# A change to a kernel

A Trainium2 kernel in raw Bass. Each change is traced through the code before it is run; then its result is given, and at the end why.

## The inputs

From the reference program:

~~~python
D_MODEL = 1024
BATCH = 1
SEQ = 1024
DEPTH = 1
N_META = 16
BLOCK = 128
META_PAD = BLOCK - N_META
CONV_CH = 256
CONV_K = 31
POOL_CH = 256
POOL_WINDOWS = (2, 4, 8, 16)
POOL_GROUPS = 4
POOL_GC = POOL_CH // POOL_GROUPS
POOL_OUT = D_MODEL // POOL_GROUPS
ATT_HEADS = 4
HEAD_DIM = 128
ATT_W = ATT_HEADS * HEAD_DIM
N_BRANCH = 3
D_IN = 2 * CONV_CH + POOL_CH + 3 * ATT_W + N_BRANCH * D_MODEL
D_FF = 3 * D_MODEL
FFN_K = 3
EPS = 1e-6
kernel_name = "hybrid_conv_pool_stickbreak_gated"
_drawn_inputs = setup_inputs
def setup_inputs(seed: int = 0) -> dict:
    key = jax.random.key(seed)
    ks = jax.random.split(key, 24)
    L = DEPTH
    return {
        "x": jax.random.normal(ks[0], (BATCH, SEQ, D_MODEL), jnp.float32),
        "meta": jax.random.normal(ks[1], (N_META, D_MODEL), jnp.float32),
        "norm1": 1.0 + 0.02 * jax.random.normal(ks[2], (L, D_MODEL), jnp.float32),
        "w_in": _w(ks[3], (L, D_MODEL, D_IN), D_MODEL),
        "conv_dw_w": _w(ks[4], (L, CONV_K, CONV_CH), CONV_K),
        "conv_dw_b": 0.02 * jax.random.normal(ks[5], (L, CONV_CH), jnp.float32),
        "conv_ln_g": 1.0 + 0.02 * jax.random.normal(ks[6], (L, CONV_CH), jnp.float32),
        "conv_ln_b": 0.02 * jax.random.normal(ks[7], (L, CONV_CH), jnp.float32),
        "w_conv_out": _w(ks[8], (L, CONV_CH, D_MODEL), CONV_CH),
        "b_conv_out": 0.02 * jax.random.normal(ks[9], (L, D_MODEL), jnp.float32),
        "w_pool_grp": _w(ks[10], (L, POOL_GROUPS, POOL_GC, POOL_OUT), POOL_GC),
        "pool_scale": 1.0 + 0.02 * jax.random.normal(ks[11], (L, D_MODEL), jnp.float32),
        "w_attn_out": _w(ks[12], (L, ATT_W, D_MODEL), ATT_W),
        "w_o": _w(ks[13], (L, D_MODEL, D_MODEL), D_MODEL),
        "norm2": 1.0 + 0.02 * jax.random.normal(ks[14], (L, D_MODEL), jnp.float32),
        "w_up": _w(ks[15], (L, D_MODEL, 2 * D_FF), D_MODEL),
        "ffn_dw_w": _w(ks[16], (L, FFN_K, 2 * D_FF), FFN_K),
        "ffn_dw_b": 0.02 * jax.random.normal(ks[17], (L, 2 * D_FF), jnp.float32),
        "w_down": _w(ks[18], (L, D_FF, D_MODEL), D_FF),
        "final_norm": 1.0 + 0.02 * jax.random.normal(ks[19], (D_MODEL,), jnp.float32),
    }
def setup_inputs(seed=0):
    import zlib
    import numpy as np
    out = dict(_drawn_inputs(seed))
    spreads = {}
    factors = {'norm1': 3.889,
     'conv_dw_b': 23.767,
     'conv_ln_g': 60.136,
     'conv_ln_b': 64.0,
     'b_conv_out': 46.184,
     'pool_scale': 6.392,
     'norm2': 13.122,
     'ffn_dw_b': 12.816,
     'final_norm': 8.053}
    for name, (base, spread) in spreads.items():
        noise = np.random.default_rng([zlib.crc32(name.encode()), seed]).standard_normal(out[name].shape)
        drawn = base * np.exp(spread * noise) if base else spread * noise
        out[name] = __import__('jax').numpy.asarray(drawn.astype(out[name].dtype))
    for name, factor in factors.items():
        out[name] = (out[name] * factor).astype(out[name].dtype)
    return out
~~~

## The kernel

This version passes the check below. Parts that the changes do not touch are left out, as marked.

~~~python
import concourse.bass as bass
from concourse import mybir
from contextlib import ExitStack
def hybrid_trunk_kernel(nc, x, meta, norm1, w_in, conv_dw_w, conv_dw_b, conv_ln_g, conv_ln_b, w_conv_out,
                        b_conv_out, w_pool_grp, pool_scale, w_attn_out, w_o, norm2, w_up, ffn_dw_w,
                        ffn_dw_b, w_down, final_norm, out):
    f32, f32r = mybir.dt.float32, mybir.dt.float32r
    ALU, ACT = mybir.AluOpType, mybir.ActivationFunctionType
    COPY = ACT.Copy
    P = 128
    SEQ, DM = x.shape[1], x.shape[2]
    NMETA = meta.shape[0]
    T = NMETA + SEQ
    KC = DM // P
    NT = -(-T // P)
    TP = NT * P
    REST = T - (NT - 1) * P
    TAPS, CONV = conv_dw_w.shape[1], conv_dw_w.shape[2]
    CC = CONV // P
    GRPS, GC, GOUT = w_pool_grp.shape[1:]
    POOLC = GRPS * GC
    WINDOWS = (2, 4, 8, 16)
    ATTW = w_attn_out.shape[1]
    DH = P
    HEADS = ATTW // DH
    FF = w_down.shape[1]
    FC = FF // P
    FTAPS = ffn_dw_w.shape[1]
    EPS = 1e-6
    SCALE = float(DH) ** -0.5
    COL_POOL = 2 * CONV
    COL_Q = COL_POOL + POOLC
    COL_K, COL_V, COL_GATE = COL_Q + ATTW, COL_Q + 2 * ATTW, COL_Q + 3 * ATTW
    GROUPS = [(i, 3) for i in range(0, NT, 3)]
    THIRD = [(i * P, min(ni * P, T - i * P)) for i, ni in GROUPS]
    NU = len(THIRD)
    TW = THIRD[0][1]
    QW = T // 4
    TILES = [(i, n) for i in range(T // QW) for n in reversed(range((QW * (i + 1) - 2) // P + 1))]
    LAST = [n == 0 for _, n in TILES]
    FIRST = [k == 0 or TILES[k - 1][0] != TILES[k][0] for k in range(len(TILES))]
    MASKED = [P * n + P - 1 >= QW * i for i, n in TILES]
    NS = len(TILES)
    STEPS = NS * HEADS
    MASKED_Z = -1e30
    FILL_STEPS = NS - 3
    VGROUPS = [(i, 3) for i in reversed(range(0, NT, 3))]
    C_N1, C_N2, C_BC, C_PS = 0, KC, 2 * KC, 3 * KC
    C_CB = 4 * KC
    C_LG, C_LB = C_CB + CC, C_CB + 2 * CC
    C_CW = C_CB + 3 * CC
    C_FW = C_CW + TAPS * CC
    C_FB = C_FW + FTAPS * 2 * FC
    NCOL = C_FB + 2 * FC
    SLOT_Q0 = 2 * CC
    SLOT_ATT = SLOT_Q0 + 3
    SLOT_MIX = SLOT_ATT + 3 * (HEADS - 1) + POOLC // P
    SLOT_OUT = SLOT_MIX + 4 * KC
    SLOT_FFN = SLOT_OUT + KC
    HALF_SLOTS = 6 + KC // 2
    SLOT_END = SLOT_FFN + 2 * FC + FC // 3 * (KC // 2)
    UNIT_Q0 = NU * SLOT_Q0
    UNIT_ATT = UNIT_Q0 + 3 * NU
    UNIT_MIX = UNIT_ATT + NU * HEADS + NU * (SLOT_MIX - SLOT_ATT)
    UNIT_OUT = UNIT_MIX + 2 * NU * 3 * KC
    UNIT_FFN = UNIT_OUT + NU * KC
    HALF_UP, HALF_DOWN = 6 * NU, NU * KC
    HALF_UNITS = HALF_UP + HALF_DOWN
    DVE_MIX = UNIT_MIX
    DVE_FFN = DVE_MIX + 3 * NU * KC
    ACT_OUT = 3 * NU * KC
    ACT_FFN = ACT_OUT + NU * KC
    OUT_ORDER = [(m, tt) for tt in range(NU) for m in (0, 1)] + \
                [(m, tt) for m in range(2, KC - 2) for tt in range(NU)] + \
                [(m, tt) for tt in range(NU) for m in (KC - 2, KC - 1)]
    TAIL = NU * (KC - 2)
    EARLY = KC // 2
    MIX_HI = [(1, 2, 4), (3, 5, 8), (6, 7, 9)]
    def slot_att(h, j):
        return SLOT_ATT + 3 * h + j
    def unit_att(h):
        return UNIT_ATT + (4 * NU) * h
# ... lines 83 to 97 left out
    def fillers(h):
        return 3 * NU if h < HEADS - 1 else NU * (POOLC // P)
    def fill_bound(h, idx):
        return -(-KC * fillers(h) * min(idx, FILL_STEPS) // FILL_STEPS)
    def fill_ended(h, idx):
        return range(fill_bound(h, idx - 1) // KC, fill_bound(h, idx) // KC) if idx >= 1 else range(0)
    def split_pieces(t, lag, parts):
        due = []
        for h in range(HEADS):
            for idx in range(NS):
                for f in fill_ended(h, idx):
                    piece = t - (h * NS + idx + lag)
                    if f % NU == NU - 1 and 0 <= piece < parts:
                        due.append((slot_att(h, f // NU) + 2, piece))
        return due
    B = 4
    ctx = ExitStack()
    with ctx:
        base = [-(-nc.sbuf_base // 32) * 32]
        def place(name, shape, dtype, at):
            return nc.alloc_sbuf_tensor_at(name, shape, dtype, offset=at)
        def take(name, shape, dtype=f32):
            n = B
            for s in shape[1:]:
                n *= s
            at = base[0]
            base[0] += -(-n // 32) * 32
            return place(name, shape, dtype, at)
# ... lines 126 to 136 left out
        HN = base[0]
        hn_hi = take("hn_hi", [P, KC, T], f32r)
        hn_lo = take("hn_lo", [P, KC, T], f32r)
        ATT = base[0]
        att_hi = take("att_hi", [P, HEADS, T], f32r)
        att_lo = take("att_lo", [P, HEADS, T], f32r)
        R = base[0]
        U, UP = T * B, TP * B
        assert R + 20 * T * B <= nc.sbuf_usable_end, (R, nc.sbuf_usable_end)
        xn = place("xn", [P, NT, DM], f32, R)
        QK = 2 * U + 2 * UP
# ... lines 148 to 151 left out
        R_VT = R + 2 * QK
        vt = place("vt", [P, TP], f32, R_VT)
        R_V = R_VT + UP
        v_hi = place("v_hi", [P, NT, DH], f32r, R_V)
        v_lo = place("v_lo", [P, NT, DH], f32r, R_V + UP)
        R_TMP = R_V + 2 * UP
        W = -(-QW * B // 32) * 32
# ... lines 159 to 170 left out
        R_CV = R_TMP + 16 * W
        cv = place("cv", [P, CC, T], f32, R_CV)
        R_PB = R_CV + CC * U
        LEFT = WINDOWS[-1]
# ... lines 175 to 183 left out
        R_MIX = R + 11 * U + KC * P * B
# ... lines 185 to 200 left out
        UW = -(-(FTAPS - 1 + T) // 8) * 8
# ... lines 202 to 205 left out
        RING = 6
# ... lines 207 to 210 left out
        psum = ctx.enter_context(nc.psum_tensor("psum", [P, 8, 512], f32))
        PZ, PU, PO = [3, 4], [5, 6], 7
        def sem(name):
            return ctx.enter_context(nc.semaphore(name))
# ... lines 215 to 307 left out
        def unit_bank(j):
            return j % NU
# ... lines 310 to 312 left out
            def load(n, src, dst, again=0):
                if not (isinstance(n, int) and n < 2):
                    e.wait_ge(w_lo_done, n - 1)
                e.dma_start(dst, src).then_inc(raw_in[again], 16)
            def at_col(value):
                if isinstance(value, int):
                    return value
                return e.snap(value)
            def w_tile(w, col, width=P):
                return w[0].rearrange("(k p) n -> p k n", p=P)[:, :, bass.ds(col, width)]
            def full(s):
                return raw[s][:, :, :]
# ... lines 325 to 349 left out
            def load_gate(c, br):
                col = at_col(c * P + (COL_GATE + br * DM))
                e.wait_ge(w_lo_done, c * 4 + (SLOT_MIX + br - 1))
                e.dma_start(full(br % 2), w_tile(w_in, col)).then_inc(raw_in[br % 2], 16)
# ... lines 354 to 376 left out
            def load_up(n, j):
                for s in range(2):
                    col = at_col(j * P + s * FF)
                    load(n + s, w_tile(w_up, col), full(s), s)
            def load_half(n, j0, chunks):
                for i in range(chunks):
                    load_up(n + 2 * i, j0 + (1 + i))
                row = at_col(j0 * P)
                for m in range(KC // 2):
                    load(n + (2 * chunks + m),
                         w_down[0, bass.ds(row, 3 * P), m * 2 * P:(m + 1) * 2 * P].rearrange("(k p) n -> p k n", p=P),
                         raw[m % 2][:, 0:6, :].rearrange("p (k m) n -> p k (m n)", k=3), m % 2)
# ... lines 389 to 403 left out
        def _(e):
            def split_lo(n):
                s = n % 2
                e.wait_ge(w_hi_done, n + 1)
                e.tensor_tensor(wl[s][:, :, :], raw[s][:, :, :], wh[s][:, :, :].bitcast(f32), ALU.subtract)\
                    .then_inc(w_lo_done, 1)
            def split_lo_at(s, n, tiles=KC):
                e.wait_ge(w_hi_done, n + 1)
                e.tensor_tensor(wl[s][:, 0:tiles, :], raw[s][:, 0:tiles, :], wh[s][:, 0:tiles, :].bitcast(f32),
                                ALU.subtract).then_inc(w_lo_done, 1)
# ... lines 414 to 430 left out
            split_lo(1)
            e.wait_ge(xt_done, KC * len(GROUPS))
            for s in range(2):
                e.memset(k_hi[s][:, T:TP].bitcast(f32), 0.0).then_inc(kv_pads_set, 1)
# ... lines 435 to 438 left out
            def mask_z(t):
                i, n = TILES[t % NS]
                if MASKED[t % NS]:
                    e.wait_ge(z_copied, t + 1)
                    e.affine_select(out=zs[t % 3][:, :], in_=zs[t % 3][:, :], compare_op=ALU.is_gt, fill=MASKED_Z,
                                    base=QW * i - P * n, pattern=[[1, QW]], channel_multiplier=-1)\
                        .then_inc(z_masked, 1)
            PIECES = ((0, 3), (3, 6), (6, KC))
            def lo_pieces(t):
                for n, piece in split_pieces(t, 2, len(PIECES)):
                    s, (k0, k1) = n % 2, PIECES[piece]
                    e.wait_ge(w_hi_done, n + 1)
                    ins = e.tensor_tensor(wl[s][:, k0:k1, :], raw[s][:, k0:k1, :], wh[s][:, k0:k1, :].bitcast(f32),
                                          ALU.subtract)
                    if piece == len(PIECES) - 1:
                        ins.then_inc(w_lo_done, 1)
# ... lines 455 to 475 left out
            def splits_of_chunk(c):
                n = SLOT_MIX + c * 4
                split_lo_at(0, n + 2)
                split_lo_at(1, n + 3, HEADS + CC + 1)
                split_lo_at(0, n + 4)
# ... lines 481 to 491 left out
                split_lo(SLOT_OUT + m)
            for q, (c0, cn) in enumerate(THIRD):
                for k in range(2, KC):
                    p_ = (KC - 2) * q + k - 2
                    e.wait_ge(rstd2_done, q + 1)
                    if p_ >= 3:
                        e.wait_ge(hn2_done, (p_ - 3) // (KC - 2) * KC + 2 + (p_ - 3) % (KC - 2) + 1)
                    e.tensor_tensor(scaled[2 + p_ % 3][:, 0:cn], h2[:, k, c0:c0 + cn], rstd2[:, c0:c0 + cn], ALU.mult)\
                        .then_inc(scaled_pool, 1)
                if q == 0:
                    split_lo(SLOT_FFN)
                    split_lo(SLOT_FFN + 1)
            split_lo(SLOT_FFN + 2)
            split_lo(SLOT_FFN + 3)
            def split_half(n, chunks, tail=0):
                for i in range(2 * chunks - 2):
                    split_lo_at(i % 2, n + i)
                for m in range(KC // 2):
                    split_lo_at(m % 2, n + (2 * chunks - 2 + m), 6)
                for i in range(2 - tail):
                    split_lo_at(i % 2, n + (2 * chunks - 2 + KC // 2 + i))
            with e.Fori(0, FC // 6 - 1) as it:
                for half in range(2):
                    split_half(it * (2 * HALF_SLOTS) + (SLOT_FFN + 4 + half * HALF_SLOTS), 3)
            n = SLOT_FFN + 4 + (FC // 6 - 1) * 2 * HALF_SLOTS
            split_half(n, 3)
            split_half(n + HALF_SLOTS, 2, tail=2)
        @block.scalar
        def _(e):
            raw_count = [0, 0]
            def split_hi(n, tiles=KC, dmas=1):
                s = n % 2
                raw_count[s] += 16 * dmas
                e.wait_ge(raw_in[s], raw_count[s])
                if n >= 2:
                    e.wait_ge(unit_done, slot_left(n - 2))
                e.activation(wh[s][:, 0:tiles, :], raw[s][:, 0:tiles, :], COPY).then_inc(w_hi_done, 1)
            def split_hi_at(s, left, raw_value, tiles=KC):
                e.wait_ge(raw_in[s], raw_value)
                e.wait_ge(unit_done, left)
                e.activation(wh[s][:, 0:tiles, :], raw[s][:, 0:tiles, :], COPY).then_inc(w_hi_done, 1)
            e.preload_act_table_set("sqrt_and_others")
            def rows_in(slot, at, count, src):
                e.dma_start(rows[at:at + count, slot, :], src).then_inc(params_in, 16)
            n_params = 0
            for at, p in ((C_N1, norm1), (C_N2, norm2), (C_BC, b_conv_out), (C_PS, pool_scale)):
                rows_in(0, at, KC, p[0].rearrange("(k p) -> k p", p=P))
                n_params += 1
            for at, p in ((C_CB, conv_dw_b), (C_LG, conv_ln_g), (C_LB, conv_ln_b)):
                rows_in(0, at, CC, p[0].rearrange("(k p) -> k p", p=P))
                n_params += 1
            rows_in(0, C_CW, TAPS * CC, conv_dw_w[0].rearrange("t (k p) -> (t k) p", p=P))
            fw = ffn_dw_w[0].rearrange("t (k p) -> (t k) p", p=P)
            rows_in(1, 0, P, fw[0:P, :])
            rows_in(2, 0, FTAPS * 2 * FC - P, fw[P:FTAPS * 2 * FC, :])
            rows_in(2, FTAPS * 2 * FC - P, 2 * FC, ffn_dw_b[0].rearrange("(k p) -> k p", p=P))
            def hn_hi_group(g, ks=range(KC)):
                c0, cn = THIRD[g]
                for k in ks:
                    n = g * KC + k
                    if n == 0:
                        e.wait_ge(cols_set, 1)
                    e.wait_ge(xt_done, n + 1)
                    e.activation(hn_hi[:, k, c0:c0 + cn], psum[:, 3 + n % 4, 0:cn], COPY,
                                 scale=cols[:, C_N1 + k:C_N1 + k + 1]).then_inc(hn_hi_done, 1)
            def token_stats(g):
                i0, ni = GROUPS[g]
                e.wait_ge(x_in[g], (48, 16, 32)[g])
                for i in range(i0, i0 + ni):
                    r = P if i < NT - 1 else REST
                    if i == 0:
                        e.wait_ge(ident_set, 4)
                    if i >= 2:
                        e.wait_ge(x_ss, i - 1)
                    e.activation(junk[i % 2][0:r, :], xn[0:r, i, :], ACT.Square, accum_out=stat[0:r, i:i + 1])\
                        .then_inc(x_ss, 1)
                e.wait_ge(x_ms, g + 1)
                e.activation(stat[:, NT + i0:NT + i0 + ni], stat[:, NT + i0:NT + i0 + ni], ACT.Sqrt)\
                    .then_inc(x_std, 1)
            token_stats(0)
            split_hi(0)
            hn_hi_group(0, range(0, KC // 2))
            split_hi(1)
            hn_hi_group(0, range(KC // 2, KC))
            token_stats(1)
            hn_hi_group(1)
            token_stats(2)
            def conv_gate(c, tt):
                t0, tw = THIRD[tt]
                n = NU * c + tt
                e.wait_ge(unit_done, 2 * n + 2)
                if n >= 2:
                    e.wait_ge(dve_freed, 2 * (n - 1))
                e.activation(sig[n % 2][:, 0:tw], psum[:, unit_bank(2 * n + 1), 0:tw], ACT.Sigmoid)\
                    .then_inc(sig_done, 1)
            conv_gate(0, 0)
            hn_hi_group(2)
            for c in range(CC):
                for tt in range(0 if c else 1, NU):
                    if tt == NU - 1:
                        split_hi(2 * c + 2)
                    conv_gate(c, tt)
                split_hi(2 * c + 3)
            def qk_hi(u, dst, tt, scale):
                t0, tw = THIRD[tt]
                e.wait_ge(unit_done, u + 1)
                e.activation(dst[:, t0:t0 + tw], psum[:, unit_bank(u), 0:tw], COPY, scale=scale)\
                    .then_inc(evac_hi, 1)
            seen_masks = [0]
            def log_of(t):
                b_ = soft[t % 2]
                e.wait_ge(z_copied, t + 1)
                if MASKED[t % NS]:
                    seen_masks[0] += 1
                    e.wait_ge(z_masked, seen_masks[0])
                if t >= 2:
                    e.wait_ge(sp_done, t - 1)
                e.activation(b_[:, :], zs[t % 3][:, :], ACT.Abs).then_inc(abs_done, 1)
                e.wait_ge(abs_done, t + 1)
                e.activation(b_[:, :], b_[:, :], ACT.Exp, scale=-1.0).then_inc(exp_done, 1)
                e.wait_ge(exp_done, t + 1)
                e.activation(b_[:, :], b_[:, :], ACT.Ln, bias=1.0).then_inc(log_done, 1)
            def copy_z(t):
                e.wait_ge(z_done, t + 1)
                if t >= 3:
                    e.wait_ge(logit_done, t - 2)
                e.activation(zs[t % 3][:, :], psum[:, PZ[t % 2], 0:QW], COPY).then_inc(z_copied, 1)
            for j in range(2):
                for tt in range(NU):
                    if j == 1:
                        qk_hi(UNIT_Q0 + NU * j + tt, k_hi[0], tt, 1.0)
                split_hi(SLOT_Q0 + j + 2)
            e.preload_act_table_set("natural_log_exp_and_others")
            for tt in range(NU):
                qk_hi(UNIT_Q0 + 2 * NU + tt, q_hi[0], tt, SCALE)
                if tt >= 1:
                    copy_z(tt - 1)
                    log_of(tt - 1)
            def v_hi_group(h, g):
                u = unit_att(h) + g
                i0, ni = VGROUPS[g]
                e.wait_ge(unit_done, u + 1)
                e.activation(v_hi[:, i0:i0 + ni, :],
                             psum[:, unit_bank(u), 0:ni * P].rearrange("p (n d) -> p n d", d=DH), COPY)\
                    .then_inc(evac_hi, 1)
            def hi_pieces(t):
                for n, piece in split_pieces(t, 0, 2):
                    s, half = n % 2, KC // 2
                    if piece == 0:
                        raw_count[s] += 16
                        e.wait_ge(raw_in[s], raw_count[s])
                        e.wait_ge(unit_done, slot_left(n - 2))
                    ks = slice(piece * half, (piece + 1) * half)
                    ins = e.activation(wh[s][:, ks, :], raw[s][:, ks, :], COPY)
                    if piece == 1:
                        ins.then_inc(w_hi_done, 1)
# ... lines 648 to 675 left out
            RAW_MIX = list(raw_count)
            def gate_evac(c, j):
                t0, tw = THIRD[j % NU]
                u = c * (6 * NU) + (UNIT_MIX + j)
                e.wait_ge(unit_done, u + 1)
                e.activation(gate[:, j // NU, t0:t0 + tw], psum[:, unit_bank(j), 0:tw], ACT.Sigmoid)\
                    .then_inc(act_freed, 1)
# ... lines 683 to 698 left out
            def load_branch_tiles(c):
                e.wait_ge(w_lo_done, c * 4 + (SLOT_MIX + 2))
                for k, kn, w in ((0, HEADS, w_attn_out), (HEADS, CC, w_conv_out)):
                    e.dma_start(raw[1][:, k:k + kn, :],
                                w[0].rearrange("(k p) n -> p k n", p=P)[:, :, bass.ds(c * P, P)])\
                        .then_inc(raw_in[1], 16)
# ... lines 705 to 732 left out
            def mix_gates(c):
                load_branch_tiles(c)
                e.wait_ge(mix_done, c * NU)
                for j in range(3 * NU):
                    gate_evac(c, j)
                    if j % NU == NU - 1:
                        splits_mix(c, j // NU)
# ... lines 740 to 744 left out
            def mix_hi_part(k0, k1, tt):
                t0, tw = THIRD[tt]
                e.activation(mix_hi[:, k0:k1, t0:t0 + tw], mixed[:, k0:k1, t0:t0 + tw], COPY).then_inc(mix_hi_done, 1)
            def mix_hi_last(tt):
                e.wait_ge(mix_done, NU * (KC - 1) + tt + 1)
                mix_hi_part(KC - 1, KC, tt)
# ... lines 751 to 762 left out
            def h2_copy(i):
                m, (t0, tw) = OUT_ORDER[i][0], THIRD[OUT_ORDER[i][1]]
                e.wait_ge(unit_done, UNIT_OUT + i + 1)
                e.activation(h2[:, m, t0:t0 + tw], psum[:, unit_bank(i), 0:tw], COPY).then_inc(act_freed, 1)
            def square_h(m):
                e.wait_ge(res_done, OUT_ORDER.index((m, NU - 1)) + 1)
                if m >= 2:
                    e.wait_ge(ssum_done, m - 1)
                e.activation((sq_sum if m == 0 else sq_h)[:, :], h2[:, m, :], ACT.Square).then_inc(sqh_done, 1)
            def square_tail(tt):
                t0, tw = THIRD[tt]
                for b_ in range(2):
                    e.wait_ge(res_done, TAIL + 2 * tt + b_ + 1)
                    if tt == 0 and b_ == 0:
                        e.wait_ge(ssum_done, KC - 3)
                    e.activation((sq_h, sq_last)[b_][:, t0:t0 + tw], h2[:, KC - 2 + b_, t0:t0 + tw], ACT.Square)\
                        .then_inc(sqh_done, 1)
            def std2(q):
                c0, cn = THIRD[q]
                e.wait_ge(ss2_done, q + 1)
                e.activation(rstd2[:, c0:c0 + cn], psum[:, PO, 0:cn], ACT.Sqrt, scale=1.0 / DM, bias=eps[:, :])\
                    .then_inc(std2_done, 1)
            def hn2_hi(q, ks):
                c0, cn = THIRD[q]
                for k in ks:
                    if k < 2:
                        e.wait_ge(scaled_done, 2 * q + k + 1)
                        src = scaled[k]
                    else:
                        p_ = (KC - 2) * q + k - 2
                        e.wait_ge(scaled_pool, p_ + 1)
                        src = scaled[2 + p_ % 3]
                    e.activation(hn_hi[:, k, c0:c0 + cn], src[:, 0:cn], COPY,
                                 scale=cols[:, C_N2 + k:C_N2 + k + 1]).then_inc(hn2_hi_done, 1)
# ... lines 797 to 828 left out
            RAW_FFN = list(raw_count)
            def up_third(e6, which, tt, w2, bb):
                t0, tw = THIRD[tt]
                bank = psum[:, NU * which + tt, 0:tw]
                e.activation(up[which][:, FTAPS - 1 + t0:FTAPS - 1 + t0 + tw], bank, COPY)
                e.activation(acc[2 * (e6 % 2) + which][:, t0:t0 + tw], bank, ACT.Identity, scale=w2, bias=bb)\
                    .then_inc(act_freed, 1)
            def up_tile(ch, e6, which, u):
                j = ch + which * FC
                tile_n = 2 * ch + which
                if not isinstance(ch, int) or tile_n >= 2:
                    e.wait_ge(conv_done, tile_n - 1)
                if (not isinstance(ch, int) or ch >= 2) and which == 0:
                    e.wait_ge(g_done, ch - 1)
                w2 = cols[:, bass.ds(j + (C_FW + (FTAPS - 1) * 2 * FC), 1)]
                bb = cols[:, bass.ds(j + C_FB, 1)]
                for tt in range(NU):
                    e.wait_ge(unit_done, u + (tt + 1))
                    up_third(e6, which, tt, w2, bb)
            def gelu_and_hi(ch, e6):
                g = acc[2 * (e6 % 2)]
                e.wait_ge(conv_done, 2 * ch + 1)
                e.activation(g[:, :], g[:, :], ACT.Gelu_apprx_tanh).then_inc(gelu_done, 1)
                e.wait_ge(prod_done, ch + 1)
                e.activation(g_hi[:, e6 % RING, :], acc[2 * (e6 % 2) + 1][:, :], COPY).then_inc(g_hi_done, 1)
# ... lines 854 to 860 left out
                        up_tile(it6 + e6, e6, which, u0 + NU * (2 * i + which))
                        s = 2 * i + which
                        split_hi_at(which, u0 + NU * (s + 1), r0[which] + 16 * (s // 2 + 1),
                                    KC if s + 2 < 2 * chunks else 6)
                    gelu_and_hi(it6 + e6, e6)
                for m in range(KC // 2):
                    s = 2 * chunks + m
                    if last and m >= KC // 2 - 2:
                        break
                    tiles = 6 if s + 2 < count else KC
                    split_hi_at(s % 2, u0 + (2 * NU * chunks + 2 * NU * (m + 1)), r0[s % 2] + 16 * (s // 2 + 1), tiles)
            for u in range(2 * NU):
                which, j = u % 2, (u % 2) * FC
                if u == 2 * NU - 1:
                    split_hi_at(0, slot_left(SLOT_FFN), RAW_FFN[0] + 16)
                e.wait_ge(unit_done, UNIT_FFN + u + 1)
                at = j + C_FW + (FTAPS - 1) * 2 * FC
                up_third(0, which, u // 2, cols[:, at:at + 1], cols[:, C_FB + j:C_FB + j + 1])
            split_hi_at(1, slot_left(SLOT_FFN + 1), RAW_FFN[1] + 16)
            gelu_and_hi(0, 0)
            with e.Fori(0, FC // 6 - 1) as it:
                for half in range(2):
                    half_body(it * 6, half, 3, it)
            it = FC // 6 - 1
            half_body(it * 6, 0, 3, it)
            half_body(it * 6, 1, 2, it, last=True)
            e.preload_act_table_set("sqrt_and_others")
            def std_out(i):
                e.wait_ge(mso_done, i + 1)
                e.activation(stat[:, NT + i:NT + i + 1], stat[:, NT + i:NT + i + 1], ACT.Sqrt).then_inc(stdo_done, 1)
            for i in range(SEQ // P):
                e.wait_ge(ht_done, i + 1)
                if i >= 2:
                    e.wait_ge(sso_done, i - 1)
                e.activation(sq_out[i % 2][:, :].rearrange("p (a n) -> p a n", a=2), psum[:, 2 * (i % 4):2 * (i % 4) + 2, :],
                             ACT.Square, accum_out=stat[:, i:i + 1]).then_inc(sso_done, 1)
                if i >= 1:
                    std_out(i - 1)
            std_out(SEQ // P - 1)
        @block.vector
        def _(e):
            e.wait_ge(masks32_set, 3)
            e.tensor_copy(neg_tri[:, :], mask32[:, 0, :]).then_inc(masks_set, 1)
            e.tensor_copy(neg_rest[:, :], mask32[:, 1, :]).then_inc(masks_set, 1)
            def norm_group(g):
                i0, ni = GROUPS[g]
                s_in, s_out = stat[:, i0:i0 + ni], stat[:, NT + i0:NT + i0 + ni]
                e.wait_ge(x_ss, i0 + ni)
                e.tensor_scalar(s_out, s_in, 1.0 / DM, EPS, ALU.mult, ALU.add).then_inc(x_ms, 1)
                e.wait_ge(x_std, g + 1)
                e.reciprocal(s_out, s_out).then_inc(x_rstd, 1)
                e.wait_ge(x_rstd, g + 1)
                for i in range(i0, i0 + ni):
                    r = P if i < NT - 1 else REST
                    e.tensor_scalar(xn[0:r, i, :], xn[0:r, i, :], stat[0:r, NT + i:NT + i + 1], None, ALU.mult)\
                        .then_inc(xn_done, 1)
            def hn_lo_group(g):
                c0, cn = THIRD[g]
                for k in range(KC):
                    n = g * KC + k
                    e.wait_ge(hn_hi_done, n + 1)
                    e.scalar_tensor_tensor(out=hn_lo[:, k, c0:c0 + cn], in0=psum[:, 3 + n % 4, 0:cn],
                                           scalar=cols[:, C_N1 + k:C_N1 + k + 1],
                                           in1=hn_hi[:, k, c0:c0 + cn].bitcast(f32),
                                           op0=ALU.mult, op1=ALU.subtract).then_inc(hn_done, 1)
            norm_group(0)
            e.wait_ge(cols_t, 3)
            e.tensor_copy(cols[:, :], psum[:, PO, 0:NCOL]).then_inc(cols_set, 1)
            e.wait_ge(cols_set, 1)
            hn_lo_group(0)
            norm_group(1)
            hn_lo_group(1)
            norm_group(2)
            def glu_third(c, tt):
                t0, tw = THIRD[tt]
                n = NU * c + tt
                e.wait_ge(sig_done, n + 1)
                e.tensor_tensor(glu[:, c, TAPS - 1 + t0:TAPS - 1 + t0 + tw], psum[:, unit_bank(2 * n), 0:tw],
                                sig[n % 2][:, 0:tw], ALU.mult).then_inc(dve_freed, 2)
            def conv_tap(i):
                c, tap, half = i // (2 * TAPS), i // 2 % TAPS, i % 2
                ts = slice(half * T // 2, (half + 1) * T // 2)
                w = cols[:, C_CW + tap * CC + c:C_CW + tap * CC + c + 1]
                src = glu[:, c, tap + half * T // 2:tap + (half + 1) * T // 2]
                if tap == 0:
                    e.wait_ge(dve_freed, 2 * NU * (c + 1))
                    if c == 0:
                        e.wait_ge(glu_pad_set, 1)
                    e.tensor_scalar(cv[:, c, ts], src, w, cols[:, C_CB + c:C_CB + c + 1], ALU.mult, ALU.add)\
                        .then_inc(conv_chain, 1)
                else:
                    e.wait_ge(conv_chain, i - 1)
                    e.scalar_tensor_tensor(out=cv[:, c, ts], in0=src, scalar=w, in1=cv[:, c, ts],
                                           op0=ALU.mult, op1=ALU.add).then_inc(conv_chain, 1)
            taps = [0]
            def conv_taps(n):
                until = min(taps[0] + n, 2 * TAPS * CC)
                for i in range(taps[0], until):
                    conv_tap(i)
                taps[0] = until
            glu_third(0, 0)
            hn_lo_group(2)
            for tt in range(1, NU):
                glu_third(0, tt)
            for c in range(1, CC):
                for tt in range(NU):
                    conv_taps(10)
                    glu_third(c, tt)
            hi_seen = [0]
            def qk_lo(u, dst, hi, tt, scale):
                t0, tw = THIRD[tt]
                hi_seen[0] += 1
                e.wait_ge(evac_hi, hi_seen[0])
                e.scalar_tensor_tensor(out=dst[:, t0:t0 + tw], in0=psum[:, unit_bank(u), 0:tw], scalar=scale,
                                       in1=hi[:, t0:t0 + tw].bitcast(f32), op0=ALU.mult, op1=ALU.subtract)\
                    .then_inc(dve_freed, 1)
            def copy_unit(u, dst):
                e.wait_ge(unit_done, u + 1)
                e.tensor_copy(dst, psum[:, unit_bank(u), 0:dst.shape[-1]]).then_inc(dve_freed, 1)
            def softplus(t):
                e.wait_ge(log_done, t + 1)
                if t >= 1:
                    e.wait_ge(sp_split, t)
                e.scalar_tensor_tensor(out=sp[:, :], in0=zs[t % 3][:, :], scalar=0.0, in1=soft[t % 2][:, :],
                                       op0=ALU.max, op1=ALU.add).then_inc(sp_done, 1)
            def softplus_split(t):
                e.wait_ge(sp_done, t + 1)
                e.tensor_copy(sp_hi[t % 2][:, :], sp[:, :]).then_inc(sp_hi_done, 1)
                e.wait_ge(sp_hi_done, t + 1)
                e.tensor_tensor(sp_lo[t % 2][:, :], sp[:, :], sp_hi[t % 2][:, :].bitcast(f32), ALU.subtract)\
                    .then_inc(sp_split, 1)
            for j in range(3):
                for tt, (t0, tw) in enumerate(THIRD):
                    u = UNIT_Q0 + NU * j + tt
# ... lines 995 to 1002 left out
            def v_lo_group(h, g):
                u = unit_att(h) + g
                i0, ni = VGROUPS[g]
                hi_seen[0] += 1
                e.wait_ge(evac_hi, hi_seen[0])
                e.tensor_tensor(v_lo[:, i0:i0 + ni, :],
                                psum[:, unit_bank(u), 0:ni * P].rearrange("p (n d) -> p n d", d=DH),
                                v_hi[:, i0:i0 + ni, :].bitcast(f32), ALU.subtract).then_inc(dve_freed, 1)
            v_lo_group(0, 0)
            v_lo_group(0, 1)
# ... lines 1013 to 1060 left out
            def link(ins):
                ins.then_inc(win_chain, 1)
                chained[0] += 1
                e.wait_ge(win_chain, chained[0])
# ... lines 1065 to 1130 left out
            def mix_lo_part(k0, k1, tt, hi_count):
                t0, tw = THIRD[tt]
                e.wait_ge(mix_hi_done, hi_count)
                e.tensor_tensor(mix_lo[:, k0:k1, t0:t0 + tw], mixed[:, k0:k1, t0:t0 + tw],
                                mix_hi[:, k0:k1, t0:t0 + tw].bitcast(f32), ALU.subtract).then_inc(mix_split, 1)
# ... lines 1136 to 1143 left out
            def residual(i):
                m, (t0, tw) = OUT_ORDER[i][0], THIRD[OUT_ORDER[i][1]]
                e.wait_ge(xt2_done, i + 1)
                e.wait_ge(act_freed, ACT_OUT + i + 1)
                e.tensor_tensor(h2[:, m, t0:t0 + tw], h2[:, m, t0:t0 + tw], psum[:, PZ[0] + i % 5, 0:tw], ALU.add)\
                    .then_inc(res_done, 1)
            def sum_tail(tt):
                t0, tw = THIRD[tt]
                for b_ in range(2):
                    e.wait_ge(sqh_done, KC - 2 + 2 * tt + b_ + 1)
                    if b_ == 1:
                        e.wait_ge(ssum_done, KC - 3 + 2 * tt + 1)
                    elif tt == 0:
                        e.wait_ge(ssum_done, KC - 3)
                    e.tensor_tensor(sq_sum[:, t0:t0 + tw], sq_sum[:, t0:t0 + tw], (sq_h, sq_last)[b_][:, t0:t0 + tw],
                                    ALU.add).then_inc(ssum_done, 1)
            def rstd2_of(q):
                c0, cn = THIRD[q]
                e.wait_ge(std2_done, q + 1)
                e.reciprocal(rstd2[:, c0:c0 + cn], rstd2[:, c0:c0 + cn]).then_inc(rstd2_done, 1)
                e.wait_ge(rstd2_done, q + 1)
                for k in range(2):
                    if q >= 1:
                        e.wait_ge(hn2_done, KC * (q - 1) + k + 1)
                    e.tensor_tensor(scaled[k][:, 0:cn], h2[:, k, c0:c0 + cn], rstd2[:, c0:c0 + cn], ALU.mult)\
                        .then_inc(scaled_done, 1)
            def hn2_lo(q, ks):
                c0, cn = THIRD[q]
                for k in ks:
                    src = scaled[k] if k < 2 else scaled[2 + ((KC - 2) * q + k - 2) % 3]
                    e.wait_ge(hn2_hi_done, KC * q + k + 1)
                    e.scalar_tensor_tensor(out=hn_lo[:, k, c0:c0 + cn], in0=src[:, 0:cn],
                                           scalar=cols[:, C_N2 + k:C_N2 + k + 1],
                                           in1=hn_hi[:, k, c0:c0 + cn].bitcast(f32),
                                           op0=ALU.mult, op1=ALU.subtract).then_inc(hn2_done, 1)
# ... lines 1179 to 1208 left out
            def conv3(ch, e6, which, evacuated=None):
                j = ch + which * FC
                tile_n = 2 * ch + which
                a_ = acc[2 * (e6 % 2) + which]
                e.wait_ge(act_freed, evacuated or tile_n * NU + (ACT_FFN + NU))
                w1 = cols[:, bass.ds(j + (C_FW + 2 * FC), 1)]
                w0 = cols[:, bass.ds(j + C_FW, 1)]
                e.scalar_tensor_tensor(out=a_[:, :], in0=up[which][:, 1:1 + T], scalar=w1, in1=a_[:, :],
                                       op0=ALU.mult, op1=ALU.add).then_inc(tap_chain, 1)
                e.wait_ge(tap_chain, tile_n + 1)
                e.scalar_tensor_tensor(out=a_[:, :], in0=up[which][:, 0:T], scalar=w0, in1=a_[:, :],
                                       op0=ALU.mult, op1=ALU.add).then_inc(conv_done, 1)
            def product(ch, e6):
                g, v = acc[2 * (e6 % 2)], acc[2 * (e6 % 2) + 1]
                e.wait_ge(gelu_done, ch + 1)
                e.wait_ge(conv_done, 2 * ch + 2)
                e.tensor_tensor(v[:, :], g[:, :], v[:, :], ALU.mult).then_inc(prod_done, 1)
            def product_lo(ch, e6):
                v = acc[2 * (e6 % 2) + 1]
                e.wait_ge(g_hi_done, ch + 1)
                e.tensor_tensor(g_lo[:, e6 % RING, :], v[:, :], g_hi[:, e6 % RING, :].bitcast(f32), ALU.subtract)\
                    .then_inc(g_done, 1)
            def down(u, m):
                for tt, (t0, tw) in enumerate(THIRD):
                    e.wait_ge(unit_done, u + (NU * m + tt + 1))
                    e.tensor_tensor(h2[:, m, t0:t0 + tw], h2[:, m, t0:t0 + tw], psum[:, NU * (m % 2) + tt, 0:tw],
                                    ALU.add).then_inc(dve_freed, 1)
# ... lines 1236 to 1252 left out
            conv3(0, 0, 1, ACT_FFN + 2 * NU)
            product(0, 0)
            product_lo(0, 0)
            with e.Fori(0, FC // 6 - 1) as it:
                half_body(it, 0, 3)
                half_body(it, 1, 3)
            half_body(FC // 6 - 1, 0, 3)
            half_body(FC // 6 - 1, 1, 2)
            def finish(i):
                e.wait_ge(stdo_done, i + 1)
                e.reciprocal(stat[:, NT + i:NT + i + 1], stat[:, NT + i:NT + i + 1]).then_inc(rstdo_done, 1)
                e.wait_ge(rstdo_done, i + 1)
                if i == 0:
                    e.wait_ge(final_g_in, 16)
                if i >= 3:
                    e.wait_ge(stored[i % 3], 16 * (i // 3))
                e.scalar_tensor_tensor(out=y_out[i % 3][:, :].rearrange("p (a n) -> p a n", a=2),
                                       in0=psum[:, 2 * (i % 4):2 * (i % 4) + 2, :], scalar=stat[:, NT + i:NT + i + 1],
                                       in1=final_g[:, :].rearrange("p (a n) -> p a n", a=2),
                                       op0=ALU.mult, op1=ALU.mult).then_inc(y_done, 1)
            for i in range(SEQ // P):
                e.wait_ge(sso_done, i + 1)
                e.tensor_scalar(stat[:, NT + i:NT + i + 1], stat[:, i:i + 1], 1.0 / DM, EPS, ALU.mult, ALU.add)\
                    .then_inc(mso_done, 1)
                if i >= 1:
                    finish(i - 1)
            finish(SEQ // P - 1)
        @block.tensor
        def _(e):
            def passes(dst, w_pair, r_pair, start, stop):
                (a_h, a_l), (r_h, r_l) = w_pair, r_pair
                e.matmul(dst, a_h, r_h, start=start, stop=False)
                e.matmul(dst, a_h, r_l, start=False, stop=False)
                return e.matmul(dst, a_l, r_h, start=False, stop=stop)
            def tiles(s, ks, rhs, tt, bank, j0=0, ks_rhs=None):
                t0, tw = THIRD[tt]
                for k in ks:
                    last = passes(psum[:, bank, 0:tw], (wh[s][:, k, :], wl[s][:, k, :]),
                                  (rhs[0][:, k, t0:t0 + tw], rhs[1][:, k, t0:t0 + tw]),
                                  start=k == 0, stop=k == KC - 1)
                return last
            hn = (hn_hi, hn_lo)
            def xn_transposes(g, part):
                i0, ni = GROUPS[g]
                e.wait_ge(xn_done, i0 + ni)
                for k in range(part * KC // 2, (part + 1) * KC // 2):
                    n = g * KC + k
                    if n >= 4:
                        e.wait_ge(hn_done, n - 3)
                    for i in range(i0, i0 + ni):
                        r = P if i < NT - 1 else REST
                        last = e.transpose(psum[:, 3 + n % 4, (i - i0) * P:(i - i0) * P + r],
                                           xn[0:r, i, k * P:(k + 1) * P], ident[0:r, 0:r])
                    last.then_inc(xt_done, 1)
            def conv_unit(c, tt, s):
                if c == 0 and s == 0:
                    e.wait_ge(hn_done, KC * (tt + 1))
                u = 2 * NU * c + 2 * tt + s
                if tt == 0:
                    e.wait_ge(w_lo_done, 2 * c + s + 1)
                if u >= NU:
                    e.wait_ge(dve_freed, u - NU + 1)
                last = tiles(s, range(KC), hn, tt, unit_bank(u))
                last.then_inc(unit_done, 1)
            e.wait_ge(ident_set, 5)
            xn_transposes(0, 0)
            e.wait_ge(params_in, 16 * 11)
            at = 0
            for slot, count in ((0, C_FW), (1, P), (2, NCOL - C_FW - P)):
                e.transpose(psum[:, PO, at:at + count], rows[0:count, slot, :], ident[0:count, 0:count])\
                    .then_inc(cols_t, 1)
                at += count
            xn_transposes(0, 1)
            for tt in range(NU):
                for s in range(2):
                    conv_unit(0, tt, s)
                    if tt < NU - 1:
                        xn_transposes(tt + 1, s)
            for c in range(1, CC):
                for tt in range(NU):
                    for s in range(2):
                        conv_unit(c, tt, s)
            def head0_unit(j, tt):
                u = UNIT_Q0 + NU * j + tt
                if tt == 0:
                    e.wait_ge(w_lo_done, SLOT_Q0 + j + 1)
                e.wait_ge(dve_freed, u - NU + 1)
                last = tiles((SLOT_Q0 + j) % 2, range(KC), hn, tt, unit_bank(u))
                last.then_inc(unit_done, 1)
            for j in range(2):
                for tt in range(NU):
                    head0_unit(j, tt)
            def scores(t):
                h, (i, n) = t // NS, TILES[t % NS]
                p_ = h % 2
                if t >= 2:
                    e.wait_ge(z_copied, t - 1)
                if t % NS == 0:
                    e.wait_ge(dve_freed, UNIT_Q0 + 2 * NU + 1 if h == 0 else unit_att(h))
                    e.wait_ge(kv_pads_set, 5)
                if t % NS == 1 and h >= 1:
                    e.wait_ge(dve_freed, unit_att(h))
                ks, qs = slice(n * P, (n + 1) * P), slice(i * QW, (i + 1) * QW)
                passes(psum[:, PZ[t % 2], 0:QW], (k_hi[p_][:, ks], k_lo[p_][:, ks]), (q_hi[p_][:, qs], q_lo[p_][:, qs]),
                       True, True).then_inc(z_done, 1)
            def weigh(t):
                i, n = TILES[t % NS]
                e.wait_ge(a_split, t + 1)
                if FIRST[t % NS]:
                    n_o = (t // NS) * (T // QW) + i
                    if n_o >= 1:
                        e.wait_ge(o_evac, n_o)
                if t % NS == 0:
                    e.wait_ge(dve_freed, unit_att(t // NS) + NU)
                passes(psum[:, PO, 0:QW], (v_hi[:, n, :], v_lo[:, n, :]), (a_hi[t % 2][:, :], a_lo[t % 2][:, :]),
                       FIRST[t % NS], LAST[t % NS]).then_inc(o_mm, 1)
            def v_transposes(h, g):
                u = unit_att(h) + g
                i0, ni = VGROUPS[g]
                e.wait_ge(dve_freed, u - NU + 1)
                for i in range(i0, i0 + ni):
                    last = e.transpose(psum[:, unit_bank(u), (i - i0) * P:(i - i0 + 1) * P], vt[:, i * P:(i + 1) * P],
                                       ident[:, :])
                last.then_inc(unit_done, 1)
            def filler(h, idx, part):
                n0, n1 = fill_bound(h, idx), fill_bound(h, idx + 1)
                cut = n0 + 2 if idx == 0 else n1
                for n in (range(n0, cut), range(cut, n1))[part]:
                    f, k = divmod(n, KC)
                    u, slot = unit_att(h) + NU + f, slot_att(h, f // NU)
                    if k == 0:
                        if f % NU == 0:
                            e.wait_ge(w_lo_done, slot + 1)
                        e.wait_ge(dve_freed, u - NU + 1)
                    last = tiles(slot % 2, [k], hn, f % NU, unit_bank(u))
                    if k == KC - 1:
                        last.then_inc(unit_done, 1)
            head0_unit(2, 0)
# ... lines 1391 to 1423 left out
            def freed_in_mix(c, j):
                if j < NU or j >= 4 * NU:
                    e.wait_ge(dve_freed, c * (3 * NU) + (DVE_MIX + (j - NU + 1 if j < NU else j - 4 * NU + 1)))
                else:
                    e.wait_ge(act_freed, c * (3 * NU) + (j - NU + 1))
            def gate_unit(c, br, tt):
                n = c * 4 + (SLOT_MIX + br)
                j = NU * br + tt
                if tt == 0:
                    e.wait_ge(w_lo_done, n + 1)
                freed_in_mix(c, j)
                last = tiles(br % 2, range(KC), hn, tt, unit_bank(j))
                last.then_inc(unit_done, 1)
# ... lines 1437 to 1484 left out
            def out_unit(i):
                m, tt = OUT_ORDER[i]
                if i < 2 * NU and m == 0:
                    e.wait_ge(mix_lo_early, tt + 1)
                    e.wait_ge(mix_split, 2 * tt + 2)
                if i < NU:
                    e.wait_ge(dve_freed, DVE_FFN - NU + i + 1)
                else:
                    e.wait_ge(act_freed, ACT_OUT + i - NU + 1)
                e.wait_ge(w_lo_done, SLOT_OUT + m + 1)
                last = tiles(m % 2, range(KC), (mix_hi, mix_lo), tt, unit_bank(i))
                last.then_inc(unit_done, 1)
            def x_transposes(i):
                m, (i0, ni) = OUT_ORDER[i][0], GROUPS[OUT_ORDER[i][1]]
                if i >= 5:
                    e.wait_ge(res_done, i - 4)
                for tile in range(i0, i0 + ni):
                    r, src = (P, x_again[:, tile, :]) if tile < NT - 1 else (REST, x_last[0:REST, :])
                    at = (tile - i0) * P
                    last = e.transpose(psum[:, PZ[0] + i % 5, at:at + r], src[:, m * P:(m + 1) * P], ident[0:r, 0:r])
                last.then_inc(xt2_done, 1)
            def sum_of_squares(q):
                c0, cn = THIRD[q]
                e.wait_ge(ssum_done, KC - 3 + 2 * q + 2)
                if q >= 1:
                    e.wait_ge(std2_done, q)
                e.matmul(psum[:, PO, 0:cn], ones[:, :], sq_sum[:, c0:c0 + cn], start=True, stop=True)\
                    .then_inc(ss2_done, 1)
# ... lines 1513 to 1524 left out
            def up_tile(n, s, ups, downs):
                e.wait_ge(w_lo_done, n + s + 1)
                for tt in range(NU):
                    if s < 2:
                        e.wait_ge(dve_freed, downs + (NU * (s - 2) + tt + 1))
                    else:
                        e.wait_ge(act_freed, ups + (NU * (s - 2) + tt + 1))
                    last = tiles(s % 2, range(KC), hn, tt, NU * (s % 2) + tt)
                    last.then_inc(unit_done, 1)
# ... lines 1534 to 1539 left out
                def down_pass(m, tt, ks):
                    s, (t0, tw) = (m // 2) % 2, THIRD[tt]
                    for k in ks:
                        r = (3 * half + k) % RING
                        last = passes(psum[:, NU * (m % 2) + tt, 0:tw],
                                      (wh[s][:, 2 * k + m % 2, :], wl[s][:, 2 * k + m % 2, :]),
                                      (g_hi[:, r, t0:t0 + tw], g_lo[:, r, t0:t0 + tw]), k == 0, k == 2)
                    return last
# ... lines 1548 to 1592 left out
_INS = ["x", "meta", "norm1", "w_in", "conv_dw_w", "conv_dw_b", "conv_ln_g", "conv_ln_b", "w_conv_out", "b_conv_out",
        "w_pool_grp", "pool_scale", "w_attn_out", "w_o", "norm2", "w_up", "ffn_dw_w", "ffn_dw_b", "w_down",
        "final_norm"]
def kernel(**inputs):
# ... lines 1597 to 1602 left out
    for name in _INS:
        a = _np.ascontiguousarray(inputs[name])
        arrays[f"in_{name}_dram"] = a
        args.append(nc.dram_tensor(f"in_{name}_dram", a.shape, _mybir.dt.from_np(a.dtype), kind="ExternalInput").ap())
    shape = arrays["in_x_dram"].shape
    out = nc.dram_tensor("out_dram", shape, _mybir.dt.float32, kind="ExternalOutput").ap()
# ... lines 1609 to 1612 left out
~~~

## The check

Each version is built for the chip and then run in the instruction-level simulator with its race detector on. The run must end, and the outputs must be finite and agree with the reference within bounds. A version can fail by a data race, a semaphore race, a deadlock, NaN or inf, wrong values, a read of memory that it has not written, or a refusal by the build. The simulator fills memory that was never written with NaN and refuses most reads of bytes that still belong to an earlier tile. The race detector takes semaphore waits and drains, with what follows from them, as order. Queue order serves between TensorE's matmuls and transposes, except in the row-tile case below; on another engine it does not order a compute instruction's write after an earlier compute instruction's read, whatever the distance. It also counts as data races, when nothing orders them, two engines on one PSUM bank and 32-partition quadrant, reads included; two matmuls from different row tiles of one tiling mode into one bank and quadrant; and two Pool instructions in which different Q7 cores both read or both write the same 16 partitions, the cores being counted from each operand's start partition. A wait on an engine's compute instruction covers its earlier compute instructions. Most reads of SBUF or PSUM bytes last written under another tensor's name are refused, padding included.

## Change 1, to the kernel above

~~~diff
--- before.py
+++ after.py
@@ -570,12 +570,12 @@
                     .then_inc(x_std, 1)
             token_stats(0)
             split_hi(0)
-            hn_hi_group(0, range(0, KC // 2))
             split_hi(1)
-            hn_hi_group(0, range(KC // 2, KC))
+            hn_hi_group(0)
             token_stats(1)
-            hn_hi_group(1)
+            hn_hi_group(1, range(0, KC // 2))
             token_stats(2)
+            hn_hi_group(1, range(KC // 2, KC))
             def conv_gate(c, tt):
                 t0, tw = THIRD[tt]
                 n = NU * c + tt
@@ -923,9 +923,9 @@
                                            scalar=cols[:, C_N1 + k:C_N1 + k + 1],
                                            in1=hn_hi[:, k, c0:c0 + cn].bitcast(f32),
                                            op0=ALU.mult, op1=ALU.subtract).then_inc(hn_done, 1)
-            norm_group(0)
             e.wait_ge(cols_t, 3)
             e.tensor_copy(cols[:, :], psum[:, PO, 0:NCOL]).then_inc(cols_set, 1)
+            norm_group(0)
             e.wait_ge(cols_set, 1)
             hn_lo_group(0)
             norm_group(1)
@@ -1315,13 +1315,13 @@
                 last = tiles(s, range(KC), hn, tt, unit_bank(u))
                 last.then_inc(unit_done, 1)
             e.wait_ge(ident_set, 5)
-            xn_transposes(0, 0)
             e.wait_ge(params_in, 16 * 11)
             at = 0
             for slot, count in ((0, C_FW), (1, P), (2, NCOL - C_FW - P)):
                 e.transpose(psum[:, PO, at:at + count], rows[0:count, slot, :], ident[0:count, 0:count])\
                     .then_inc(cols_t, 1)
                 at += count
+            xn_transposes(0, 0)
             xn_transposes(0, 1)
             for tt in range(NU):
                 for s in range(2):
~~~

### Trace

1. The hunks, in order.
- Scalar: `split_hi(1)` now precedes all of `hn_hi_group(0)`; `hn_hi_group(1)` is cut into k 0..3 and k 4..7 with `token_stats(2)` between them. Touches `wh`, `raw_in`, `w_hi_done`, `xt_done`, `hn_hi_done`, PSUM banks 3..6, `stat`, `junk`, `x_ss`, `x_ms`, `x_std`.
- Vector: `norm_group(0)` moves after the `cols` copy from bank PO = 7. Touches `cols_t`, `cols_set`, `xn_done`.
- Tensor: `xn_transposes(0, 0)` moves after the three parameter transposes. Touches `params_in`, `cols_t`, banks 3..6 and 7.

2. Constants: T = 1040, NT = 9, KC = 8, NU = 3, GROUPS = (0,3), (3,3), (6,3). Each semaphore keeps its number and order of increments: `hn_hi_done` still runs n = 0..23, `x_std` g = 0..2. Thresholds keep their meaning.

3. Start. Does the `cols` path now depend on `xn_done`? Tensor waits `ident_set` 5 and `params_in` 176; the eleven `rows_in` DMAs (4 + 3 + 1 + 3) are issued by Scalar before `token_stats(0)`. So `cols_t` reaches 3 without Vector, Vector copies, then runs `norm_group(0)`. Scalar's `token_stats(0)` waits `x_ms` 1, which that call supplies after `x_ss` 3. No cycle at the start.

4. `split_hi(1)` earlier: it waits only `raw_in[1]` 16, as n < 2 skips `unit_done`, and `load` skips its `w_lo_done` wait for n < 2. The lines issuing the first loads are left out. `raw_count` ends with the same values.

5. Group 0. Tensor part 0 waits `xn_done` 3 and fills banks 3, 4, 5, 6 for n = 0..3. Part 1, n = 4, waits `hn_done` 1 before reusing bank 3; n = 7 waits 4. Scalar n waits `xt_done` n + 1, Vector n waits `hn_hi_done` n + 1. The chain completes with `hn_done` = 8. Scalar and Vector never share a bank unordered, because n + 4 on Scalar needs `xt_done` n + 5, which needs `hn_done` n + 1.

6. Bank 7: Vector's copy waits `cols_t` 3, which covers all three transposes. Scalar reads `cols` after `e.wait_ge(cols_set, 1)` at n = 0, Vector after its own wait. Both reads are ordered.

7. Group 1, first half. Scalar `token_stats(1)` needs `x_ms` 2 from `norm_group(1)`, which Vector reaches after `hn_lo_group(0)`; `xn_done` becomes 6. Tensor runs `conv_unit(0, 0, 0)` (`hn_done` 8, `w_lo_done` 1), then `xn_transposes(1, 0)`: n = 8..11 wait `hn_done` 5..8, met. `xt_done` = 12. Scalar does n = 8..11, so `hn_hi_done` = 12.

8. The new position of `token_stats(2)`. Scalar issues three Square activations (`x_ss` to 9), then `e.wait_ge(x_ms, g + 1)` with g = 2, so 3. Who gives the third `x_ms`? Only `norm_group(2)`, by `e.tensor_scalar(s_out, s_in, 1.0 / DM, EPS, ALU.mult, ALU.add).then_inc(x_ms, 1)`. The Vector order is unchanged there: `hn_lo_group(1)`, then `norm_group(2)`.

9. What does `hn_lo_group(1)` need? It runs n = 8..15 with `e.wait_ge(hn_hi_done, n + 1)`. n = 8..11 pass with 12, giving `hn_done` = 12. n = 12 waits for 13. Increment 13 comes from `hn_hi_group(1, range(KC // 2, KC))`, which stands on Scalar after `token_stats(2)` and so behind the wait for `x_ms` 3. No other printed line increments `hn_hi_done` or `x_ms`. Scalar waits on Vector, and Vector waits on Scalar. The Trainium skill, "PSUM — Partial Sum Buffer", states that the ScalarE and VectorE queues are strict FIFO, so neither engine passes its wait. The cycle holds on every schedule.

10. The other engines at that point. Tensor runs `conv_unit(0, 0, 1)`, then n = 12..15 (`hn_done` 9..12, met), so `xt_done` = 16. `conv_unit(0, 1, 0)` then waits `hn_done` 16 and stops. Pool stops at the latest at `e.wait_ge(xt_done, KC * len(GROUPS))`, value 24.

11. Is there a race before the stop? `token_stats(2)` writes `junk[i % 2]` after `e.wait_ge(x_ss, i - 1)`, writes `stat` columns 6..8 and reads `xn` tiles 6..8 after `x_in[2]` 32. Vector by then has touched `stat` columns 0..5 and 9..14 and `xn` tiles 0..5 only. The regions are disjoint. Units write banks 0 and 1, apart from 3..7. No operand, shape or allocation changes, so the build sees the same instructions.

12. Weighing. Hunks two and three and the move of `split_hi(1)` close by their waits. The split of group 1 around `token_stats(2)` makes a certain cycle: `x_ms` stays at 2 against a wait for 3, `hn_hi_done` stays at 12 against a wait for 13. No earlier fault was found. The forecast is a deadlock in the first norm stage.

Verdict before the run: it deadlocks (chance of passing: 2 in 100).

### Result

The version deadlocked.

~~~text
DeadlockException: Deadlock detected!
simulate(): machine quiescent with 72 timeline(s) still parked — deadlock:
  core 0 I-1388: parked on SemWait { wait: SyncWait { sync_type: semaphore, id: 124, ant_name: Some("x_ms"), wait_mode: sem_ge_imm, wait_value: Some(3), wait_reg: None }, receive_overhead_ns: 8 }
  core 0 I-160: parked on SemWait { wait: SyncWait { sync_type: semaphore, id: 132, ant_name: Some("w_lo_done"), wait_mode: sem_ge_imm, wait_value: Some(3), wait_reg: None }, receive_overhead_ns: 0 }
  core 0 I-3976: parked on SemWait { wait: SyncWait { sync_type: semaphore, id: 129, ant_name: Some("hn_hi_done"), wait_mode: sem_ge_imm, wait_value: Some(13), wait_reg: None }, receive_overhead_ns: 7 }
[cut]
~~~

## Trying a fix

Steps 8 and 9 found this fault. The message's `x_ms` wait for 3 is Scalar's in `token_stats(2)`; its `hn_hi_done` wait for 13 is Vector's in `hn_lo_group(1)`. The repair must let Vector reach `norm_group(2)` after k 0..3, matching Scalar's split. The message is cut.

~~~diff
--- before.py
+++ after.py
@@ -915,7 +915,7 @@
                     e.tensor_scalar(xn[0:r, i, :], xn[0:r, i, :], stat[0:r, NT + i:NT + i + 1], None, ALU.mult)\
                         .then_inc(xn_done, 1)
-            def hn_lo_group(g):
+            def hn_lo_group(g, ks=range(KC)):
                 c0, cn = THIRD[g]
-                for k in range(KC):
+                for k in ks:
                     n = g * KC + k
                     e.wait_ge(hn_hi_done, n + 1)
@@ -930,6 +930,7 @@
             hn_lo_group(0)
             norm_group(1)
-            hn_lo_group(1)
+            hn_lo_group(1, range(0, KC // 2))
             norm_group(2)
+            hn_lo_group(1, range(KC // 2, KC))
             def glu_third(c, tt):
                 t0, tw = THIRD[tt]
~~~

Vector finishes n = 8..11 with `hn_hi_done` 12, then supplies `x_ms` 3 and, after `x_std` 3, `xn_done` 9. Scalar continues with n = 12..15 and Vector follows, so `hn_done` reaches 16 for Tensor. Every increment keeps its number and order, and no space changes. The main risk is an alias or a load order in left-out lines that the deadlock hid; the printed waits show none. Chance of passing: 93 in 100.

The patched version passed the check.

The run confirms that the deadlock is gone and that no race followed in the simulator; the patched version was not run on a chip. The patch cures the fault and keeps the whole change. The subtractions for n = 12..15 now stand behind `norm_group(2)`. Its wait for `x_std` 3 adds no order to them, because Scalar issues that increment before its second half of group 1. Placing only the square-root part of `token_stats(2)`, with its wait for `x_ms` 3, after Scalar's second half would also break the cycle, so the repair need not lie in Vector's order, as the try said it must.

## Why change 1 failed

The rule comes from the code: in one engine's in-order stream, a wait must not stand ahead of an increment without which the awaited count cannot be reached. Before the change, `hn_hi_group(1)` ran whole before `token_stats(2)`, which kept the two engines in step. The Trainium skill, "Debugging Trainium Hangs", lists unsatisfiable semaphore waits as a cause of hangs, so a chip would hang too (not run).

The trace in hindsight. Steps 8 and 9 decided it, and they hold. Step 4 rested on left-out lines for the first two loads; Scalar's reaching the wait in `token_stats(2)` settles that `split_hi(1)` completed in its earlier place. Step 10's stop for Pool rested partly on left-out lines, and the cut message shows neither it nor Tensor's wait for `hn_done` 16. Step 10 omitted the `w_lo_done` 3 wait that is printed. The patched version keeps all the reorderings of the change, which supports steps 3 to 6 in the simulator.

To carry over. When a wait comes to stand ahead of an increment in one engine's stream, because either was moved, find what supplies the awaited count, on whichever engine, and check whether it or anything queued before it needs, directly or through further engines, an increment that now lies behind the wait.
